# A change to a kernel

A Trainium2 kernel in raw Bass. Each change is traced through the code before it is run; then its result is given, and at the end why.

## The inputs

From the reference program:

~~~python
D_MODEL = 1024
BATCH = 1
SEQ = 512
DEPTH = 2
CTX_LEN = 256
GRID_W = 64
N_EVEN = (DEPTH + 1) // 2
N_ODD = DEPTH // 2
EPS = 1e-6
D_FOURIER = D_MODEL // 2
N_FOURIER_GROUPS = 4
FOURIER_GROUP_DIM = D_FOURIER // N_FOURIER_GROUPS
D_HYENA = D_MODEL // 2
HYENA_EMB_DIM = 33
HYENA_BANDS = (HYENA_EMB_DIM - 1) // 2
HYENA_FILTER_WIDTH = 64
HYENA_TARGET = 1e-2
HYENA_FAST_DECAY_PCT = 0.3
HYENA_SLOW_DECAY_PCT = 1.5
HYENA_MIN_DECAY = math.log(HYENA_TARGET) / HYENA_FAST_DECAY_PCT
HYENA_MAX_DECAY = math.log(HYENA_TARGET) / HYENA_SLOW_DECAY_PCT
MLA_HEADS = 16
Q_LORA_RANK = 256
KV_LORA_RANK = 128
QK_NOPE_DIM = 64
QK_ROPE_DIM = 32
V_HEAD_DIM = 64
QK_HEAD_DIM = QK_NOPE_DIM + QK_ROPE_DIM
ROPE_THETA = 10000.0
Q_BLOCK = 128
D_FF = 2816
N_MEM = 256
DA_HEADS = 4
DA_HEAD_DIM = 64
DA_V_DIM = 2 * DA_HEAD_DIM
DA_WIDTH = DA_HEADS * DA_V_DIM
HG_HEADS = 4
HG_DK = 128
HG_DV = 128
HG_WIDTH = HG_HEADS * HG_DV
HG_CHUNK = 64
HG_MIN_FORGET = 1e-20
MX_HEADS = 4
CONV_W = 3
def setup_inputs(seed=0):
    out = dict(first_inputs(seed))
    for name, value in second_inputs(seed + 1).items():
        if name != "x":
            out[name + "_2"] = value
    return out
def setup_inputs(seed=0):
    import zlib
    import numpy as np
    out = dict(_drawn_inputs(seed))
    spreads = {}
    factors = {'ctx': 3.252,
     'norm1': 7.996,
     'norm2': 33.733,
     'b_mod': 3.244,
     'ffn_conv_b': 64.0,
     'hy_conv_b': 8.0,
     'hy_filt_b1': 8.0,
     'hy_filt_b2': 8.0,
     'hy_filt_b3': 8.0,
     'hy_freq': 8.0,
     'mla_q_a_norm': 63.108,
     'mla_kv_a_norm': 64.0,
     'mla_q_norm': 58.258,
     'mla_k_norm': 64.0,
     'da_lambda_2': 3.129,
     'da_norm_g_2': 33.149,
     'hg_lb_fwd_2': 8.0,
     'hg_lb_bwd_2': 8.0,
     'hg_norm_g_2': 29.293,
     'conv_b_2': 6.651,
     'mem_2': 4.727,
     'w_mem_kv_2': 4.661}
    for name, (base, spread) in spreads.items():
        noise = np.random.default_rng([zlib.crc32(name.encode()), seed]).standard_normal(out[name].shape)
        drawn = base * np.exp(spread * noise) if base else spread * noise
        out[name] = __import__('jax').numpy.asarray(drawn.astype(out[name].dtype))
    for name, factor in factors.items():
        out[name] = (out[name] * factor).astype(out[name].dtype)
    return out
~~~

## The kernel

This version passes the check below. Parts that the changes do not touch are left out, as marked.

~~~python
import math
from contextlib import ExitStack
from functools import partial
from itertools import chain, count
import numpy as np
import concourse.bass as bass
from concourse import mybir
ALU = mybir.AluOpType
ACT = mybir.ActivationFunctionType
AX = mybir.AxisListType.X
F32 = mybir.dt.float32
F32R = mybir.dt.float32r
# ... lines 13 to 15 left out
S = 512
# ... lines 17 to 28 left out
FRONT = 3
# ... lines 30 to 53 left out
    def at(self, *key):
        if not Steps.counted:
            return self.sem, self.value.get(key, 0)
        return self.sem, self.value[key]
# ... lines 58 to 110 left out
        before = self.former[key]
# ... lines 112 to 146 left out
class Ring:
# ... lines 148 to 171 left out
    def ask(self, upto):
        while self.asked < min(upto, len(self.splits)):
            src, n = self.splits[self.asked]
            for key, tile in self.carried.get(self.asked, ()):
                if key[1] == 2 * FRONT:
# ... lines 177 to 188 left out
        at = self.beside.setdefault(self.n, [])
        if name not in at:
            at.append(name)
    def ap(self, r):
        src, parts, n = self.order[r]
        return self.tile[0:parts, self.slot[r], 0:n]
# ... lines 195 to 210 left out
        self.last, self.kt = units[-1][0], units[-1][2]
class Linear:
    def __init__(self, ring, name):
        self.ring, self.name, self.groups = ring, name, []
# ... lines 215 to 238 left out
def program(nc, dr, out):
    ctx = ExitStack()
    with ctx:
# ... lines 242 to 247 left out
        ringt = sb("ring", [128, SLOTS, SLOT])
# ... lines 249 to 259 left out
        T = sb("T", [128, NT, 512])
# ... lines 261 to 275 left out
        ring = Ring(ringt, [sem(f"ring{i}_landed") for i in range(SLOTS)])
# ... lines 277 to 283 left out
        sv = works["seven"]
# ... lines 285 to 291 left out
        def buf(off, *dims):
            n = 1
            for d in dims:
                n *= d
            assert off + n <= ARENA, (off, n)
            a = AR[:, off:off + n]
            if len(dims) == 2:
                a = a.rearrange("p (a b) -> p a b", a=dims[0])
            elif len(dims) == 3:
                a = a.rearrange("p (a b c) -> p a b c", a=dims[0], b=dims[1])
            return a
# ... lines 303 to 310 left out
        def ffn_plan(name, wname, dname, i, nst):
            sizes = [6, 6, 5, 5] if nst == 2 else [11, 11]
            L = Linear(ring, name)
            L.sizes, L.bounds, L.nst, L.i = sizes, [sum(sizes[:p]) for p in range(len(sizes) + 1)], nst, i
# ... lines 315 to 323 left out
        def seven_plan(name, wname, dname, i):
            L = Linear(ring, name)
            L.sizes, L.nst, L.i, L.slots = [3, 4, 5, 5, 5], 1, i, 10
            L.bounds = [sum(L.sizes[:p]) for p in range(len(L.sizes) + 1)]
            up, down = dr[wname][i], dr[dname][i]
            L.rows(up, 0, 2 * FRONT, 8, kind="up")
            L.unit, L.downs, L.down_last = {}, {}, []
            def made(kind, j, n, loads=()):
                p = L.unit[kind, j] = len(ring.splits)
                ring.splits.append((None, n))
                ring.made[p] = (L, kind, j)
                if loads:
                    ring.carried[p] = [((L.name, x), up[x]) for j_ in loads for x in (2 * j_, 2 * j_ + 1)]
            rows = [(x, n) for x in range(len(L.sizes)) for n in range(8)]
            def some(at, n):
                for _ in range(n):
                    x, row = rows.pop(0)
                    L.rows(down, row, row + 1, L.sizes[x], per=6, k0=L.bounds[x], kind=x)
                    L.downs.setdefault(at, []).append(L.groups[-1])
                    if row == 7:
                        L.down_last.append(L.groups[-1].last)
            after = dict(zip(range(4, 22), (2, 2, 2, 2, 2, 2, 2, 1, 1, 2, 2, 2, 1, 1, 1, 1, 1, 1)))
            for j in range(FRONT, FT + 1):
                if j < FT:
                    made("11", j, 512, range(j, j + 2) if j == FRONT else range(j + 1, min(j + 2, FT)))
                if j > FRONT:
                    made("3 12", j - 1, 1024)
                if j < FT:
                    made("1 2", j, 1024)
                else:
                    some("between", 1)
                if j > FRONT:
                    made("4 22", j - 1, 1024)
                some(j, after.get(j, 0))
            some("end", len(rows))
            return L
        L_in = Linear(ring, "fh_in").rows(dr["fh_w_in"], 0, 2, 8)
        L_in.rows(dr["fh_w_in"], 4, 16, 8).rows(dr["fh_w_in"], 2, 4, 8)
        L_out = Linear(ring, "fh_out").rows(dr["fh_w_out"], 0, 8, 8)
        L_ffn0 = ffn_plan("ffn0", "ffn_w_up", "ffn_w_down", 0, 2)
        L_a = Linear(ring, "mla_a").rows(dr["mla_w_a"], 0, 3, 8)
        L_o = Linear(ring, "mla_o").rows(dr["mla_w_o"], 0, 8, 8)
        L_ffn1 = ffn_plan("ffn1", "ffn_w_up", "ffn_w_down", 1, 1)
        L_tok, L_mq, L_hg, L_hv, L_mix, L_ffb = [], [], [], [], [], []
        for l_ in range(2):
            t_ = Linear(ring, f"tok{l_}")
            for c_ in range(3):
                t_.group(c_, chunk("w_in_tok", l_, c_))
            L_tok.append(t_)
            L_mq.append(Linear(ring, f"mq{l_}").rows(dr["w_in_feat"][l_], 12, 16, 8))
            L_hg.append(Linear(ring, f"hg{l_}").rows(dr["w_in_feat"][l_], 0, 12, 8))
            t_ = Linear(ring, f"hv{l_}")
            for c_ in (3, 4):
                t_.group(c_, chunk("w_in_tok", l_, c_))
            L_hv.append(t_)
            L_mix.append(Linear(ring, f"mix{l_}").crossed(dr["w_out"][l_], 2, 12, 6).rows(dr["w_out"][l_], 2, 8, 12, per=6))
# ... lines 380 to 387 stand in the diff
                return ring.ap(r), ring.landed(r)
            L, kind, j = ring.made[p]
            gate, val = raw_tiles(L, j)
            if kind == "11":
                return ring.ap(gate)[:, 0:512], ring.landed(gate)
# ... lines 393 to 399 stand in the diff
                return ring.frees(ring.place.get(p, 0), steps, "low", p)
            up = steps.up("low", p)
            L, kind, j = ring.made[p]
            if kind in ("3 12", "4 22"):
                ring.frees_too(raw_tiles(L, j)[kind == "4 22"], steps)
            return up
        def low_done(p):
            return (split.v if p in in_vector else split.g).at("low", p)
        def rest_v(dve, p):
            n = ring.splits[p][1]
            dve.wait_ge(*split.a.at("high", p))
            dve.tensor_tensor(WL[:, p % SPLITS, 0:n], unit_source(p)[0], WH[:, p % SPLITS, 0:n],
                              ALU.subtract).then_inc(*low_up(split.v, p))
        def cast_to(act, upto):
            while ring.cast <= min(upto, len(ring.splits) - 1):
                p = ring.cast
                ring.cast += 1
                n = ring.splits[p][1]
                src, ready = unit_source(p)
                act.wait_ge(*ready)
                if p >= SPLITS:
                    act.wait_ge(*split.pe.at("used", p - SPLITS))
                act.copy(WH[:, p % SPLITS, 0:n], src).then_inc(*split.a.up("high", p))
        def rest_to(pool, upto):
            while ring.rest <= min(upto, len(ring.splits) - 1):
                p = ring.rest
                ring.rest += 1
                if p in in_vector:
                    continue
                n = ring.splits[p][1]
                pool.wait_ge(*split.a.at("high", p))
                pool.tensor_tensor(WL[:, p % SPLITS, 0:n], unit_source(p)[0], WH[:, p % SPLITS, 0:n],
                                   ALU.subtract).then_inc(*low_up(split.g, p))
        def pair_pe(pe, L, ins, pair):
            last_of(pair_pieces_pe(pe, L, ins, pair))
        def pair_pieces_pe(pe, L, ins, pair):
            opened = []
            for g in pair:
                streams = ins(g)
                (p, k0, k1), = g.units
                assert ring.next() == p and (k0, k1) == (0, g.kt)
                opened.append((g, streams, [bank.take(L.name, g.key, i) for i in range(len(streams))], p))
            for k in range(pair[0].kt):
                c = slice(k * 128, k * 128 + 128)
                for g, streams, bs, p in opened:
                    if k == 0:
                        pe.wait_ge(*low_done(p))
                    for i, (get, N, ready) in enumerate(streams):
                        o = PS[bs[i]][:, 0:N]
                        if k == 0:
                            pe.wait_ge(*bank.free(L.name, g.key, i))
# ... lines 451 to 460 left out
        def unit_pe(pe, L, g, unit, streams, bs, order=None):
# ... lines 462 to 499 left out
        def linear_pe(pe, L, ins, beside=None, groups=None, front=0):
# ... lines 501 to 694 left out
        def first_sums_pe(pe, name, N, r):
            b = bank.take("sum", name)
            pe.wait_ge(*bank.free("sum", name))
            pe.wait_ge(*nm.v.at("first", name, 7))
            pe.matmul(PS[b][:, 0:N], ones[:, :], T[:, r, 0:N], True, True).then_inc(*nm.pe.up("total", name))
        def totals_pe(pe, sums, beside):
            b = bank.take("sum", sums[0])
            pe.wait_ge(*bank.free("sum", sums[0]))
# ... lines 703 to 721 left out
                pool.tensor_copy(T[:, acc, 0:N], src).then_inc(*nm.g.up("add", name, k))
            else:
                pool.wait_ge(*nm.g.at("add", name, k - 1))
                pool.tensor_tensor(T[:, acc, 0:N], T[:, acc, 0:N], src, ALU.add).then_inc(*nm.g.up("add", name, k))
# ... lines 726 to 730 left out
        def whole_pe(pe, name, N, at, shared=None):
# ... lines 732 to 739 left out
        def root_v(dve, name, N, DD, r, eps):
            dve.wait_ge(*nm.pe.at("total", name))
            dve.tensor_scalar(T[:, r, 0:N], ps("sum", name)[:, 0:N], 1.0 / DD, eps, ALU.mult,
                              ALU.add).then_inc(*bank.emptied(("sum", name), nm.v, "ms", name))
# ... lines 744 to 830 left out
        def norm_v(dve, name, sts, c0, n):
            q, w = sts[0], sum(x.N for x in sts) // 4
# ... lines 833 to 836 left out
        def norm_a(act, name, sts, c0, n):
            root_a(act, sts[0].name, sum(x.N for x in sts) // 4, 0)
# ... lines 839 to 852 left out
        def ln_pe(pe, q, done):
            name = q.name
            mean, first, second = (bank.take(x, name) for x in ("mean", "first", "sum"))
            for x in ("mean", "first", "sum"):
# ... lines 857 to 872 left out
        def spread_v(dve, q):
# ... lines 874 to 876 left out
            dve.scalar_tensor_tensor(t, ps("sum", q.name)[:, 0:128], 1.0 / D, T[:, 2, 0:128], ALU.mult,
                                     ALU.subtract).then_inc(*bank.emptied(("sum", q.name), nm.v))
# ... lines 879 to 1057 left out
        def turn_u_pe(pe, s):
            L, LT = LEN[s]
            pe.wait_ge(*lin.v.at("in end"))
# ... lines 1061 to 1066 left out
        def tables_pe(pe):
# ... lines 1068 to 1073 left out
            pe.wait_ge(*lin.a.at("in end"))
# ... lines 1075 to 1460 left out
        def ffn_pe(pe, L, ready, beside=None):
# ... lines 1462 to 1468 left out
        def ffn_a(act, L, cw, cb, val_conv, down_a, end=lambda: None, beside=iter(())):
            slots = 8 if L.nst == 2 else 12
            for x, g in enumerate(L.groups):
# ... lines 1472 to 1478 left out
                n, val = nn // 2, nn % 2
                if val == 0 or val_conv:
                    for s in range(L.nst):
                        N = (S, SC)[s]
                        d = T[:, 2 + n % 2, 0:N] if val else gate_tile(L, n, s, val_conv)
# ... lines 1484 to 1487 left out
                        conv_a(act, fw.a, (L.name, nn, s), d, ps(L.name, g.key, s)[:, 0:N], cw(1, n + FT * val),
                               cb(n + FT * val))
                cast_to(act, g.last + 3)
                for s in range(L.nst):
                    d = gate_tile(L, n, s, val_conv)
                    if val == 0:
# ... lines 1494 to 1501 left out
            end()
            cast_to(act, g.last + 3)
        def ffn_v(dve, L, cw, val_conv, down_v, beside=iter(())):
            for x, g in enumerate(L.groups):
# ... lines 1506 to 1511 left out
                n, val = nn // 2, nn % 2
                for s in range(L.nst):
                    N = (S, SC)[s]
                    key, d = (L.name, g.key, s), gate_tile(L, n, s, val_conv)
                    if val == 0:
# ... lines 1517 to 1529 left out
                for s in range(L.nst):
                    if val:
# ... lines 1532 to 1535 left out
        def ffn_g(pool, L, down_g, end=lambda: None):
# ... lines 1537 to 1540 left out
            end()
# ... lines 1542 to 1544 left out
        def ffn1_v(dve, L, beside=iter(())):
# ... lines 1546 to 1548 left out
        def ffn1_a(act, L, sums, beside=iter(())):
# ... lines 1550 to 1559 left out
        def last_ffn_a(act, L, q, cw, cb, val_conv, beside=iter(())):
# ... lines 1561 to 1926 left out
        def lat_sum_v(dve, i):
# ... lines 1928 to 1931 left out
            dve.reciprocal(s8[:, 5:6], s8[:, 5:6]).then_inc(*att.v.up("sum", i))
        def lat_scale_g(pool, i):
            pool.wait_ge(*att.v.at("sum", i))
# ... lines 1935 to 1992 left out
        def latent(heads, last_mod, front, turn, back, values, high, banks=lambda: None, end=lambda i: None):
# ... lines 1994 to 1999 left out
            for i in range(71):
# ... lines 2001 to 2013 left out
                end(i)
# ... lines 2015 to 2064 left out
        def latent_v(dve):
# ... lines 2066 to 2068 left out
            def end(i):
# ... lines 2070 to 2077 left out
            latent(lambda n: heads_v(dve, n), latent_mods_v(dve), Nothing(), Nothing(), back, values, high, end=end)
# ... lines 2079 to 2109 left out
        class Attention:
            def __init__(self, name, q, keys, vals, scale, o, wdt, P, PT, ready):
                self.name, self.q, self.keys, self.vals, self.scale, self.o = name, q, keys, vals, scale, o
                self.wdt, self.P, self.PT, self.ready = wdt, P, PT, ready
                self.nk = sum(x.shape[1] for x in keys(0)) // 128
# ... lines 2115 to 2204 left out
        def ln_a(act, q, between=lambda: None, casts=0):
            parts_a(act, q.name, [q], True)
            between()
            kept_a(act, q.name, [q], casts)
# ... lines 2209 to 2341 left out
        def mem_keys_pe(pe, l, between):
            for n in range(4):
                if n == 1:
                    between()
# ... lines 2346 to 2353 left out
        def mem_values_pe(pe, l, between):
            for k, _ in enumerate(mem_value_pieces_pe(pe, l, [bank.take("mv", l, t) for t in range(2)])):
                if k == 1:
                    between()
# ... lines 2358 to 2370 left out
        def mem_keys_a(act, l):
            for n in range(4):
                act.wait_ge(*mem.pe.at("mk", l, n))
                act.copy(mk[:, n, :], ps("mk", l, n)[:, 0:SC]).then_inc(*bank.emptied(("mk", l, n), mem.a, "mk", l, n))
# ... lines 2375 to 2564 left out
        def units_at(l, at):
            first, last = sum(HV_TILES[:at]), sum(HV_TILES[:at + 1])
# ... lines 2567 to 2592 left out
        def hv_v(dve, l, at):
# ... lines 2594 to 2598 left out
            for p in begun:
                rest_v(dve, p + 2)
# ... lines 2601 to 2802 left out
                m = pe.transpose(PS[b][:, t * 128:t * 128 + 128], MIX[k // 4][:, t, k % 4 * 128:k % 4 * 128 + 128],
                                 ident[:, :])
            m.then_inc(*trn.pe.up("mix", l, k))
        def mix_high_a(act, l, k):
            if k < 4:
                act.wait_ge(*hg.pe.at("far", l, 3, 1))
            elif k < 8:
                act.wait_ge(*hg.v.at("K", l, 5, 3))
                act.wait_ge(*hg.g.at("Q", l, 5, 3))
            else:
                act.wait_ge(*hg.v.at("mix", l, 3))
            act.wait_ge(*trn.pe.at("mix", l, k))
            act.copy(mixed(k)[0], ps("mix", l, k)[:, :]).then_inc(*trn.a.up("mix", l, k))
        def mix_low_v(dve, l, k):
            dve.wait_ge(*trn.a.at("mix", l, k))
            dve.tensor_tensor(mixed(k)[1], ps("mix", l, k)[:, :], mixed(k)[0],
                              ALU.subtract).then_inc(*bank.emptied(("mix", l, k), trn.v, "mix", l, k))
        def mix_pe(pe, l):
            L, streams = L_mix[l], [(mixed, S, lambda k: [trn.v.at("mix", l, k)])]
            two = [(g, [bank.take(L.name, g.key, 0)]) for g in L.groups[0:2]]
            for g, bs in two:
                unit_pe(pe, L, g, g.units[0], streams, bs, (4, 5, 0, 1, 2, 3))
            for k in range(8, 12):
                mix_turn_pe(pe, l, k)
            for g, bs in two:
                unit_pe(pe, L, g, g.units[1], streams, bs)
            if l == 0:
                ring.here("mem1")
            linear_pe(pe, L, lambda g: streams, groups=L.groups[2:])
        def mix_a(act, l, q):
            cast_to(act, L_mix[l].groups[0].units[0][0] + 2)
            for k in range(8, 12):
                mix_high_a(act, l, k)
            for g in L_mix[l].groups:
                cast_to(act, g.last + 2)
                ln_sums_a(act, q, g.key, lin.v.at("res", L_mix[l].name, g.key, 0))
            mean_a(act, q)
            cast_to(act, g.last + 3)
        def mix_v(dve, l, kept):
            for k in range(8, 12):
                mix_low_v(dve, l, k)
            for g in L_mix[l].groups:
                plus_v(dve, L_mix[l], g, g.key, True, kept)
        def mix_g(pool, l, q):
            rest_to(pool, L_mix[l].groups[0].units[0][0] + 2)
            for g in L_mix[l].groups:
                rest_to(pool, g.last + 2)
                ln_sums_g(pool, q, g.key, lin.v.at("res", L_mix[l].name, g.key, 0))
            ln_g(pool, q)
            rest_to(pool, g.last + 3)
        BLOCKS = X[:, :, :].rearrange("p a (h b) -> p (a h) b", h=2)
        RAWF = buf(6144, 4, 1024)
# ... lines 2855 to 2861 stand in the diff
                    dve.tensor_tensor(XL[k][:, :, :], raw_form(k, 0, 4).rearrange("p (a b) -> p a b", a=4), XH[k][:, :, :],
                                      ALU.subtract).then_inc(*sv.v.up("low forms", q.name, k))
                    return
                for f in (0, 2):
                    dve.tensor_tensor(XL[k + f // 2][:, :, :], raw_form(k, f, 2).rearrange("p (a b) -> p a b", a=2),
                                      XH[k][:, f:f + 2, :], ALU.subtract).then_inc(
                        *(sv.v.up("low forms", q.name, k) if f else sv.v.up()))
            for k in range(4):
                dve.wait_ge(*nm.a.at("kept", q.name, k + 4))
                b12, b21, b22 = BLOCKS[:, 2 * k + 1, :], BLOCKS[:, 2 * k + 8, :], BLOCKS[:, 2 * k + 9, :]
                dve.tensor_tensor(raw_form(k, F1, 2).rearrange("p (a b) -> p a b", a=2), BLOCKS[:, 2 * k:2 * k + 10:9, :],
                                  b12.unsqueeze(1).to_broadcast([128, 2, 256]), ALU.subtract).then_inc(*sv.v.up())
                dve.wait_ge(*sv.v.now())
                dve.scalar_tensor_tensor(raw_form(k, F2S), raw_form(k, F1), -1.0, b22, ALU.mult,
                                         ALU.subtract).then_inc(*sv.v.up())
                dve.wait_ge(*sv.v.now())
# ... lines 2878 to 2883 stand in the diff
            act.copy(XH[k][:, :, :].rearrange("p a b -> p (a b)"), raw_form(k, 0, 4)).then_inc(
                *sv.a.up("forms", q.name, k))
        def block_of(r, c):
            return lambda k: (HX[:, k + 4 * r, 0, c * 256:c * 256 + 256], HX[:, k + 4 * r, 1, c * 256:c * 256 + 256])
        def form_of(f):
            return lambda k: (XH[k][:, f, :], XL[k][:, f, :] if k < 3 else XL[3 + f // 2][:, f % 2, :])
        def product_pe(pe, p, at, out, x, ready=None, opens=None):
            for k in range(4):
                c = slice(at + k * 128, at + k * 128 + 128)
                high, low = WH[:, p % SPLITS, c], WL[:, p % SPLITS, c]
                xh, xl = x(k)
                if ready is not None:
                    for done in ready(k):
                        pe.wait_ge(*done)
                if k == 0 and opens == "whole bank":
                    pe.matmul(out[0], high, HX[:, 0, 0, :], True, False)
                else:
                    pe.matmul(out[1], high, xh, k == 0 and opens == "half", False)
                pe.matmul(out[1], high, xl, False, False)
                m = pe.matmul(out[1], low, xh, False, k == 3)
            return m
        def left(b):
            return PS[b][:, :], PS[b][:, 0:256]
        def right(b):
            return PS[b][:, :], PS[b][:, 256:512]
        def seven_pe(pe, L, q, ready):
            name = L.name
            def formed(k):
                return [sv.v.at("low forms", q.name, k)]
            def begin(kind, j):
                p = L.unit[kind, j]
                assert ring.next() == p
                pe.wait_ge(*low_done(p))
                return p
            def down(g):
                o = L.bounds[g.key[0]]
                streams = [(lambda k: hidden(L, o + k, 0), S, lambda k: [fw.v.at("low", name, o + k, 0)])]
                bs = [bank.take(name, g.key, 0)]
                for unit in g.units:
                    unit_pe(pe, L, g, unit, streams, bs)
            ups = [g for g in L.groups if g.key[0] == "up"]
            linear_pe(pe, L, lambda g: [(hx, S, ready)], groups=ups, front=2)
            bank.claim("gate", 3)
            bank.claim("val", 2)
            bank.claim("five", 1)
            A, B, C = {}, {}, {}
            for i in range(FRONT, FT + 1):
                j = i - 1
                if i < FT:
                    A[i], B[i] = bank.take_in("gate", "gate", name, i), bank.take_in("val", "val", name, i)
                    C[i] = bank.take_in("five", "five", name, i)
                    p = begin("11", i)
                    if i < FRONT + 2:
                        pe.wait_ge(*bank.free("val", name, i))
                        pe.matmul(PS[B[i]][:, :], WH[:, p % SPLITS, 0:128], HX[:, 0, 0, :], True, True)
                    pe.wait_ge(*bank.free("gate", name, i))
                    product_pe(pe, p, 0, left(A[i]), block_of(0, 0), None, "whole bank").then_inc(*split.pe.up("used", p))
                if j >= FRONT:
# ... lines 2942 to 2953 left out
                else:
                    for g in L.downs["between"]:
                        down(g)
                if j >= FRONT:
# ... lines 2958 to 2961 left out
                for g in L.downs.get(i, ()):
                    down(g)
            for pool in ("five", "val", "gate"):
                bank.release(pool)
            for g in L.downs["end"]:
                down(g)
        def gate_bank(L, i):
            return ps("gate", L.name, i)
        def val_bank(L, i):
            return ps("val", L.name, i)
        def five(i):
            return T[:, 6, i % 2 * 256:i % 2 * 256 + 256]
        def seven_a(act, L, cw, cb, qf, q):
            name = L.name
            def high(n):
# ... lines 2977 to 2980 left out
                src = T[:, n % 2, :] if n < FRONT else gate_bank(L, n)[:, :]
# ... lines 2982 to 2990 left out
            def center(n, val):
                g = L.groups[2 * n + val]
# ... lines 2993 to 2995 left out
                conv_a(act, fw.a, (name, 2 * n + val, 0), T[:, 2 * val + n % 2, :], ps(name, g.key, 0)[:, :],
                       cw(1, n + FT * val), cb(n + FT * val))
# ... lines 2998 to 3001 left out
            form_a(act, qf, 0)
            form_a(act, qf, 1)
            cast_to(act, first + 3)
            form_a(act, qf, 2)
            form_a(act, qf, 3)
# ... lines 3007 to 3010 left out
            for n in range(1, FRONT):
# ... lines 3012 to 3016 left out
            for i in range(FRONT, FT + 1):
# ... lines 3018 to 3020 left out
                if i < FT:
                    act.wait_ge(*used("11", i))
                    if i >= FRONT + 2:
                        act.wait_ge(*bank.free("val", name, i))
# ... lines 3025 to 3027 left out
                if j >= FRONT:
# ... lines 3029 to 3031 left out
                if i < FT:
                    act.wait_ge(*sv.pe.at("product 5", name, i))
                    if i >= FRONT + 2:
                        act.wait_ge(*sv.v.at("five both", name, i - 2))
                    act.copy(five(i), ps("five", name, i)[:, 0:256]).then_inc(
                        *bank.emptied(("five", name, i), sv.a, "copy 5", name, i))
                    act.wait_ge(*used("1 2", i))
                    act.copy(gate_bank(L, i)[:, 256:512], val_bank(L, i)[:, 256:512]).then_inc(
                        *sv.a.up("copy 2", name, i))
                    cast_to(act, L.unit["1 2", i] + 3)
                else:
                    for g in L.downs["between"]:
                        down(g)
                if j >= FRONT:
                    act.wait_ge(*sv.pe.at("product 3", name, j))
                    act.wait_ge(*fw.v.at("low", name, j - 2, 0))
                    conv_a(act, fw.a, (name, 2 * j, 0), T[:, j % 2, :], gate_bank(L, j)[:, :], cw(1, j), cb(j))
                    cast_to(act, L.unit["4 22", j] + 3)
                    act.wait_ge(*used("4 22", j))
                    act.wait_ge(*sv.v.at("five both", name, j))
                    conv_a(act, fw.a, (name, 2 * j + 1, 0), T[:, 2 + j % 2, :], val_bank(L, j)[:, :], cw(1, FT + j),
                           cb(FT + j))
                    act.wait_ge(*fw.v.at("conv", name, 2 * j, 0))
                    act.activation(gate_bank(L, j)[:, :], T[:, j % 2, :], ACT.Silu).then_inc(
                        *fw.a.up("silu", name, j, 0))
                for g in L.downs.get(i, ()):
                    down(g)
            high(FT - 1)
            for g in L.downs["end"]:
                cast_to(act, g.last + 2)
                if is_final(L, g):
                    ln_sums_a(act, q, g.key[1], lin.v.at("res", name, g.key, 0))
            mean_a(act, q)
            cast_to(act, g.last + 3)
        def seven_v(dve, L, cw, qf, down_v):
            name = L.name
            def taps(n, val, src, key, d):
                dve.wait_ge(*fw.a.at("conv", name, 2 * n + val, 0))
                dve.scalar_tensor_tensor(d[:, 1:S], src[:, 0:S - 1], cw(0, FT * val + n), d[:, 1:S], ALU.mult,
                                         ALU.add).then_inc(*fw.v.up())
                dve.wait_ge(*fw.v.now())
                up = fw.v.up("conv", name, 2 * n + val, 0) if key is None else bank.emptied(
                    key, fw.v, "conv", name, 2 * n + val, 0)
                dve.scalar_tensor_tensor(d[:, 0:S - 1], src[:, 1:S], cw(2, FT * val + n), d[:, 0:S - 1], ALU.mult,
                                         ALU.add).then_inc(*up)
            def low(n):
                hi, lo = hidden(L, n, 0)
                dve.wait_ge(*fw.a.at("high", name, n, 0))
                if n < FRONT:
                    dve.tensor_tensor(lo, T[:, n % 2, :], hi, ALU.subtract).then_inc(*fw.v.up("low", name, n, 0))
                else:
                    dve.tensor_tensor(lo, gate_bank(L, n)[:, :], hi, ALU.subtract).then_inc(
                        *bank.emptied(("gate", name, n), fw.v, "low", name, n, 0))
# ... lines 3085 to 3095 stand in the diff
                dve.wait_ge(*low_done(L.unit["11", j]))
# ... lines 3097 to 3106 stand in the diff
                    taps(n, val, ps(*key), key, T[:, 2 * val + n % 2, :])
# ... lines 3108 to 3114 stand in the diff
                    *fw.v.up("gated", name, n, 0))
                if 1 <= n < FRONT - 1:
                    low(n - 1)
            for i in range(FRONT, FT + 1):
                j = i - 1
                if FRONT < i < FT:
                    rest_v(dve, L.unit["1 2", i])
                low(i - 2)
                if j >= FRONT:
                    dve.wait_ge(*sv.a.at("copy 3", name, j))
                    dve.wait_ge(*sv.a.at("copy 5", name, j))
                    dve.tensor_tensor(val_bank(L, j)[:, 256:512], val_bank(L, j)[:, 256:512], five(j), ALU.add).then_inc(
                        *sv.v.up("five both", name, j))
                if FRONT < i < FT:
                    sums_3_4(i)
                if FRONT + 1 < i + 1 < FT:
                    sums_1_2(i + 1)
                if i < FT:
                    dve.wait_ge(*sv.a.at("copy 2", name, i))
                    dve.wait_ge(*sv.a.at("copy 5", name, i))
                    dve.tensor_tensor(gate_bank(L, i)[:, 256:512], gate_bank(L, i)[:, 256:512], five(i),
                                      ALU.add).then_inc(*sv.v.up("five right", name, i))
                else:
                    for g in L.downs["between"]:
                        down_v(dve, L, g)
                if j >= FRONT:
                    taps(j, 0, gate_bank(L, j), None, T[:, j % 2, :])
                    taps(j, 1, val_bank(L, j), ("val", name, j), T[:, 2 + j % 2, :])
                    dve.wait_ge(*fw.v.now())
                    dve.wait_ge(*fw.a.at("silu", name, j, 0))
                    dve.scalar_tensor_tensor(gate_bank(L, j)[:, :], T[:, 2 + j % 2, :], -1.0, gate_bank(L, j)[:, :],
                                             ALU.mult, ALU.mult).then_inc(*fw.v.up("gated", name, j, 0))
# ... lines 3147 to 3153 stand in the diff
                rest_to(pool, g.last + 2)
                if is_final(L, g):
                    ln_sums_g(pool, q, g.key[1], lin.v.at("res", L.name, g.key, 0))
            ln_g(pool, q)
            rest_to(pool, g.last + 3)
        def ffb_v(dve, l, kept):
            def down(dve, L, g):
                plus_v(dve, L, g, g.key[1], g.key[0] == 0, kept)
            seven_v(dve, L_ffb[l], lambda j, n: col("conv_w_2", 132 * l + 44 * j + n), ln_1[l], down)
        def ffb_a(act, l):
            seven_a(act, L_ffb[l], lambda j, n: col("conv_w_2", 132 * l + 44 * j + n),
                    lambda n: col("conv_b_2", 44 * l + n), ln_1[l], ln_2[l])
        ln_in = ln_stream("ln_in", "ln_in_g_2", "ln_in_b_2", 0)
        ln_1 = [ln_stream(f"ln1_{l}", "ln1_g_2", "ln1_b_2", 8 * l) for l in range(2)]
        ln_2 = [ln_stream(f"ln2_{l}", "ln2_g_2", "ln2_b_2", 8 * l) for l in range(2)]
        ins_of = [ln_in, ln_2[0]]
        def tensor(pe):
            pe.wait_ge(*lds["ident"])
            pe.wait_ge(*st0.g.at("ones"))
            side = adaln_pe(pe, range(0, 4))
            next(side)
            next(side)
            for s, name in enumerate(("n0x", "n0c")):
                first_sums_pe(pe, name, (S, SC)[s], s)
            next(side)
            ring.ask(2)
            last_of(side)
            ring.ask(SPLITS)
            ring.here("inputs")
            in_pe(pe, beside_each(filter_pe(pe), asked_pe("in", 4), columns_pe("in", 4, 1)))
            side = adaln_pe(pe, MIXER_CHUNKS, True)
            mixer_pe(pe, side)
            out_pe(pe)
            sts = mod_streams("n1", 0, 3, "norm2")
            ffn_pe(pe, L_ffn0, lambda s: parts_done("n1", sts, s), beside_each(asked_pe("late", 0), columns_pe("ffn0", 1, 1)))
            norm_pe(pe, ["n2x", "n2c"], 16)
            low_rank_pe(pe)
            latent_pe(pe)
            mla_out_pe(pe)
            ring.here("mem0")
            sts = mod_streams("n3", 1, 3, "norm2")[0:1]
            ffn_pe(pe, L_ffn1, lambda s: parts_done("n3", sts, s))
            ln_pe(pe, ln_in, lin.v.at("res", L_ffn1.name, L_ffn1.groups[-1].key, 0))
            mem_keys_pe(pe, 0, lambda: whole_pe(pe, ln_in.name, S, 0))
            for l in range(2):
                ready = parts_done(ins_of[l].name, [ins_of[l]], 0, True)
                tok_pe(pe, l, ready)
                bank.claim("ds", 4)
                bank.claim("mq", 2)
                diff(lambda stage, i: da_pe(pe, l, stage, i), mem_pe(pe, l, ready), (4, 3, 0), PIECES[l])
                bank.release("ds")
# ... lines 3205 to 3216 left out
                ln_pe(pe, ln_1[l], lin.v.at("res", L_mix[l].name, 7, 0))
                if l == 0:
                    mem_keys_pe(pe, 1, lambda: whole_pe(pe, ln_1[0].name, S, 0))
                else:
                    whole_pe(pe, ln_1[1].name, S, 0)
                ready1 = parts_done(ln_1[l].name, [ln_1[l]], 0, True)
                seven_pe(pe, L_ffb[l], ln_1[l], ready1)
                ln_pe(pe, ln_2[l], lin.v.at("res", L_ffb[l].name, L_ffb[l].groups[-1].key, 0))
# ... lines 3225 to 3227 left out
        def vector(dve):
            dve.wait_ge(*lds["pv"])
            for l in range(2):
                b = pv[:, PCOLS["conv_b_2"] + 44 * l + FT + FRONT:PCOLS["conv_b_2"] + 44 * l + 2 * FT]
# ... lines 3232 to 3247 left out
            lin.v.mark("in end")
# ... lines 3249 to 3264 left out
            for l in range(2):
# ... lines 3266 to 3275 left out
                ln_v(dve, ln_1[l])
                ffb_v(dve, l, ln_1[l].name)
                if l == 0:
                    ln_v(dve, ln_2[l])
            spread_v(dve, ln_2[1])
            dve.wait_ge(*nm.pe.at("whole", ln_2[1].name))
            for k in range(8):
                dve.wait_ge(*(nm.v if k < OFF else nm.g).at("off", ln_2[1].name, k))
                up = nm.v.up("last", k) if k < 7 else bank.emptied(("whole", ln_2[1].name), nm.v, "last", k)
                dve.scalar_tensor_tensor(X[:, k, :], X[:, k, :], col("ln2_g_2", 8 + k), ps("whole", ln_2[1].name)[:, :],
                                         ALU.mult, ALU.mult).then_inc(*up)
        def scalar(act):
            act.wait_ge(*lds["pv"])
            act.wait_ge(*st0.g.at("zero"))
            act.activation(cs[:, :, 0], pv[:, PCOLS["c"]:PCOLS["c"] + 8], ACT.Silu).then_inc(*mod.a.up())
            act.activation(cs[:, :, 1], pv[:, PCOLS["c_ctx"]:PCOLS["c_ctx"] + 8], ACT.Silu).then_inc(*mod.a.up("cond"))
            act.wait_ge(*lds["x"])
            first_sums_a(act, "n0x", lambda k: X[:, k, :], S, 0)
            act.wait_ge(*lds["cx"])
            act.wait_ge(*nm.v.at("first", "n0x", 7))
            first_sums_a(act, "n0c", lambda k: CX[:, k, :], SC, 1)
            sts = mod_streams("n0", 0, 0, "norm1")
            side = adaln_a(act, range(0, 4))
            next(side)
            next(side)
            for q in sts:
                root_a(act, q.name, q.N, q.r)
            next(side)
            cast_to(act, 1)
            last_of(side)
            parts_a(act, "n0", sts)
            cast_to(act, SPLITS - 1)
            in_a(act, beside_each(filter_a(act), cond_a(act, "in", 5)))
            lin.a.mark("in end")
            side = adaln_a(act, MIXER_CHUNKS)
            mixer_a(act, side)
            out_a(act)
            norm_a(act, "n1", mod_streams("n1", 0, 3, "norm2"), 10, 2)
            ffn1_a(act, L_ffn0, ["n2x", "n2c"], cond_a(act, "late", 1))
            norm_a(act, "n2", mod_streams("n2", 1, 0, "norm1"), 16, 2)
            low_rank_a(act)
            latent_a(act)
            mla_out_a(act)
            norm_a(act, "n3", mod_streams("n3", 1, 3, "norm2")[0:1], 22, 2)
            last_ffn_a(act, L_ffn1, ln_in, lambda j, n: col("ffn_conv_w", 66 + 22 * j + n),
                       lambda n: col("ffn_conv_b", 22 + n), False)
            ln_a(act, ln_in, lambda: mem_keys_a(act, 0))
            for l in range(2):
                tok_a(act, l)
                diff(lambda stage, i: da_a(act, l, stage, i), mem_a(act, l), (4, 3, 1), filled(l))
                A = mem_attention(l)
                memory(lambda stage, i: (Nothing(), exp_a, turn_a, Nothing())[stage](act, A, i), recur_casts_a(act, l))
                recur_in_a(act, l)
                recurrence(lambda at: hv_a(act, l, at), lambda h: equal_a(act, l, h), lambda lev, h: level_a(act, l, lev, h),
# ... lines 3330 to 3336 stand in the diff
            for k in range(8):
                act.wait_ge(*nm.v.at("last", k))
                act.activation(X[:, k, :], X[:, k, :], ACT.Identity, bias=col("ln2_b_2", 8 + k)).then_inc(
                    *nm.a.up("last", k))
        def gpsimd(pool):
            pool.memset(cs[:, :, :], 0.0).then_inc(*st0.g.up("zero"))
            pool.memset(ones[:, :], 1.0).then_inc(*st0.g.up("ones"))
            rest_to(pool, 1)
            parts_g(pool, "n0", mod_streams("n0", 0, 0, "norm1"))
            rest_to(pool, SPLITS - 1)
            in_g(pool)
            mixer_g(pool)
            out_g(pool)
            parts_g(pool, "n1", mod_streams("n1", 0, 3, "norm2"))
            ffn1_g(pool, L_ffn0, ["n2x", "n2c"])
            parts_g(pool, "n2", mod_streams("n2", 1, 0, "norm1"))
            low_rank_g(pool)
            latent_g(pool)
            mla_out_g(pool)
            parts_g(pool, "n3", mod_streams("n3", 1, 3, "norm2")[0:1])
            last_ffn_g(pool, L_ffn1, ln_in)
            for l in range(2):
                tok_g(pool, l)
                for g in L_mq[l].groups:
                    rest_to(pool, g.last + 2)
                rest_to(pool, g.last + 3)
                recur_in_g(pool, l)
                none_ = Nothing()
                recurrence(none_, none_, lambda lev, h: level_g(pool, l, lev, h), none_, none_, lambda h: iter(()), none_)
                mix_g(pool, l, ln_1[l])
                seven_g(pool, L_ffb[l], ln_1[l], ln_2[l])
        def sync(sp):
            sp.dma_start(pv[:, :], dr["pv"]).then_inc(*lds["pv"])
            sp.dma_start(ident[:, :], dr["ident"]).then_inc(*lds["ident"])
            sp.dma_start(X[:, :, :], dr["xT"]).then_inc(*lds["x"])
            sp.dma_start(CX[:, :, :], dr["ctxT"]).then_inc(*lds["cx"])
            sp.dma_start(buf(20480, 640).bitcast(I32), dr["masks"]).then_inc(*lds["masks"])
            for r in range(len(ring.order) + 1):
                for name in ring.beside.get(r, ()):
                    if name == "inputs":
                        sp.dma_start(rows[:, :], dr["rows"]).then_inc(*lds["rows"])
                        sp.dma_start(sm[:, 64:68].bitcast(I32), dr["pos"]).then_inc(*lds["pos"])
                        sp.dma_start(sm[:, 68:76], dr["invf2"]).then_inc(*lds["invf"])
                        sp.dma_start(zin[0:33, :], dr["zT"]).then_inc(*lds["z"])
                        sp.dma_start(wf[0:64, :], dr["filt_w"]).then_inc(*lds["fw"])
                        sp.dma_start(tabs, dr["rope1f"].rearrange("p (a b) -> p a b", a=4)).then_inc(*lds["rope"])
                    elif name == "cond in":
                        sp.wait_ge(*nm.a.at("high", "n0", 15))
                        sp.wait_ge(*nm.v.at("low", "n0", 14))
                        sp.wait_ge(*nm.g.at("low", "n0", 15))
                        sp.dma_start(cond["in"], dr["cond"].rearrange("p (a b) -> p a b", a=2)).then_inc(*lds["cond in"])
                    elif name == "cond late":
# ... lines 3389 to 3446 left out
    for L in (S, SC):
# ... lines 3448 to 3461 left out
    for s_, L in enumerate((S, SC)):
# ... lines 3463 to 3557 left out
~~~

## The check

Each version is built for the chip and then run in the instruction-level simulator with its race detector on. The run must end, and the outputs must be finite and agree with the reference within bounds. A version can fail by a data race, a semaphore race, a deadlock, NaN or inf, wrong values, a read of memory that it has not written, or a refusal by the build. The simulator fills memory that was never written with NaN and refuses most reads of bytes that still belong to an earlier tile.

## Change 1, to the kernel above

~~~diff
--- before.py
+++ after.py
@@ -380,8 +380,12 @@
             L_ffb.append(seven_plan(f"ffb{l_}", "w_up", "w_down", l_))
         in_vector = {p + 2 for t_ in L_hv for g_ in t_.groups for p, _, _ in g_.units}
         in_vector |= {p for p, (_, kind, _) in ring.made.items() if kind == "1 2"}
+        in_vector |= {g_.last for t_ in L_ffb for g_ in (*t_.groups[3:5], *t_.groups[-8:])}
         def raw_tiles(L, j):
             return ring.named.get((L.name, 2 * j), 0), ring.named.get((L.name, 2 * j + 1), 0)
+        early_sums = buf(5120, 2, 512)
+        def sums_at(j):
+            return early_sums if j == FRONT + 1 else T[:, 4:6, :]
         def unit_source(p):
             if p not in ring.made:
                 r = ring.place.get(p, 0)
@@ -393,7 +397,7 @@
             if kind == "3 12":
                 return ring.ap(gate), sv.v.at("sum 4", L.name, j)
             if kind == "1 2":
-                return T[:, 4:6, :].rearrange("p a b -> p (a b)"), sv.v.at("sum 2", L.name, j)
+                return sums_at(j).rearrange("p a b -> p (a b)"), sv.v.at("sum 2", L.name, j)
             return ring.ap(val), sv.v.at("sum 4", L.name, j)
         def low_up(steps, p):
             if p not in ring.made:
@@ -2855,7 +2859,7 @@
         F1, F3, F2S, F4 = range(4)
         def raw_form(k, f, n=1):
             return RAWF[:, k, f * 256:(f + n) * 256]
-        def forms_v(dve, q):
+        def forms_v(dve, q, between):
             def low(k):
                 dve.wait_ge(*sv.a.at("forms", q.name, k))
                 if k < 3:
@@ -2878,6 +2882,8 @@
                 dve.scalar_tensor_tensor(raw_form(k, F4), raw_form(k, F2S), -1.0, b21, ALU.mult,
                                          ALU.subtract).then_inc(*sv.v.up("forms", q.name, k))
             for k in range(4):
+                if k == 2:
+                    between()
                 low(k)
         def form_a(act, q, k):
             act.wait_ge(*sv.v.at("forms", q.name, k))
@@ -3085,11 +3091,12 @@
             def sums_1_2(j):
                 gate, val = raw_tiles(L, j)
                 dve.wait_ge(*ring.landed(val))
-                dve.tensor_tensor(T[:, 4, :], ring.ap(val)[:, 0:512], ring.ap(val)[:, 512:1024], ALU.add).then_inc(
+                one, two = sums_at(j)[:, 0, :], sums_at(j)[:, 1, :]
+                dve.tensor_tensor(one, ring.ap(val)[:, 0:512], ring.ap(val)[:, 512:1024], ALU.add).then_inc(
                     *sv.v.up("sum 1", name, j))
                 dve.wait_ge(*ring.landed(gate))
                 dve.wait_ge(*sv.v.at("sum 1", name, j))
-                dve.tensor_tensor(T[:, 5, :], T[:, 4, :], ring.ap(gate)[:, 0:512], ALU.add).then_inc(
+                dve.tensor_tensor(two, one, ring.ap(gate)[:, 0:512], ALU.add).then_inc(
                     *sv.v.up("sum 2", name, j))
             def sums_3_4(j):
                 gate, val = raw_tiles(L, j)
@@ -3097,10 +3104,11 @@
                 dve.tensor_tensor(ring.ap(gate)[:, 0:512], ring.ap(gate)[:, 0:512], ring.ap(val)[:, 0:512],
                                   ALU.add).then_inc(*sv.v.up("sum 3", name, j))
                 dve.wait_ge(*sv.v.at("sum 3", name, j))
-                dve.tensor_tensor(ring.ap(val)[:, 0:512], T[:, 5, :], ring.ap(gate)[:, 512:1024],
+                dve.tensor_tensor(ring.ap(val)[:, 0:512], sums_at(j)[:, 1, :], ring.ap(gate)[:, 512:1024],
                                   ALU.add).then_inc(*sv.v.up("sum 4", name, j))
             sums_1_2(FRONT)
-            forms_v(dve, qf)
+            forms_v(dve, qf, lambda: (rest_v(dve, L.groups[3].last), rest_v(dve, L.groups[4].last)))
+            sums_1_2(FRONT + 1)
             for n in range(FRONT):
                 for val in range(2):
                     key = (name, ("up", 2 * n + val), 0)
@@ -3108,7 +3116,6 @@
                     if n == FRONT - 1 and not val:
                         rest_v(dve, L.unit["1 2", FRONT])
                         sums_3_4(FRONT)
-                        sums_1_2(FRONT + 1)
                 dve.wait_ge(*fw.v.now())
                 dve.wait_ge(*fw.a.at("silu", name, n, 0))
                 dve.tensor_tensor(T[:, n % 2, :], T[:, n % 2, :], T[:, 2 + n % 2, :], ALU.mult).then_inc(
@@ -3147,7 +3154,10 @@
                 for g in L.downs.get(i, ()):
                     down_v(dve, L, g)
             low(FT - 1)
-            for g in L.downs["end"]:
+            end = L.downs["end"]
+            for x, g in enumerate(end):
+                if x + 2 < len(end):
+                    rest_v(dve, end[x + 2].last)
                 down_v(dve, L, g)
         def seven_g(pool, L, qf, q):
             for g in L.downs["end"]:
@@ -3330,7 +3340,7 @@
                            lambda h: far_a(act, l, h), lambda h: recur_out_a(act, l, h),
                            lambda h: finish_a(act, l, h), lambda k: mix_high_a(act, l, k))
                 mix_a(act, l, ln_1[l])
-                ln_a(act, ln_1[l], (lambda: mem_keys_a(act, 1)) if l == 0 else lambda: None)
+                ln_a(act, ln_1[l], (lambda: mem_keys_a(act, 1)) if l == 0 else lambda: None, l)
                 ffb_a(act, l)
                 if l == 0:
                     ln_a(act, ln_2[l], lambda: mem_values_a(act, 1))
~~~

### Trace

1. The hunks, in order.
   - `in_vector` gains the `.last` unit of up groups 3 and 4 and of the final eight groups of each `L_ffb`.
   - `early_sums = buf(5120, 2, 512)` covers arena columns 5120 to 6143. `sums_at(j)` picks it for j = 4 and `T[:, 4:6, :]` otherwise.
   - `unit_source` reads "1 2" units through `sums_at`.
   - `forms_v` takes `between`, called before `low(2)`.
   - `sums_1_2` and `sums_3_4` use `sums_at`.
   - `seven_v` passes two `rest_v` calls as `between`, and moves `sums_1_2(FRONT + 1)` ahead of the taps loop.
   - The "end" loop of `seven_v` gains `rest_v(dve, end[x + 2].last)`.
   - `ln_a` for `ln_1[l]` gets `casts = l`.

2. Space and overlap of `early_sums`. `RAWF = buf(6144, 4, 1024)` starts where the new region ends, so these two do not overlap. 5120 + 1024 = 6144 is far below RAWF's end at 10240, so the assert in `buf` holds. Other tenants of columns 5120 to 6143 (`hidden`, attention buffers) stand in lines left out, so their absence cannot be shown.

3. Use of `early_sums` by name. For j = 4, `one` is written, then `wait_ge(*sv.v.at("sum 1", name, j))`, then `two` is written from `one`. `unit_source` for ("1 2", 4) waits "sum 2" and ACT's copy reads both halves; `rest_v(dve, L.unit["1 2", 4])` at i = 4 waits "high". `sums_3_4(4)` reads `sums_at(4)[:, 1, :]`. All four readers agree on the name. The operands are SBUF tensors on all 128 partitions, legal for VectorE.

4. Does the first write of `T[:, 4:6, :]` after j = 3 come too early? With `FRONT` = 3, `sums_1_2(5)` runs at i = 4 through `if FRONT + 1 < i + 1 < FT`. By then `rest_v(L.unit["1 2", 3])` has waited ACT's "high" for that unit, so ACT's read is complete. The other readers, `rest_v` and `sums_3_4(3)`, are on the same queue, and VectorE waits for its own "sum 3" in `sums_3_4(4)`, which is issued after them and before `sums_1_2(5)`. `sums_1_2(4)` no longer touches T, so its move relaxes that hazard. Closed.

5. Does the moved `sums_1_2(4)` hang on its loads? It waits `ring.landed` of raw tiles 8 and 9, which ("11", 3) carries through `range(j, j + 2)`. These follow six up tiles in the ring. Whether their slots are free depends on `SLOTS` and on `ask`, both partly left out. The up tiles are freed by "low" steps of Pool, or of VectorE for groups 3 and 4, whose `rest_v` calls precede. No cycle is printed; the point stays open at low weight.

6. Does `between` hang? `rest_v(dve, L.groups[4].last)` waits for ACT's cast of up unit 4, before `low(2)` and `low(3)`. ACT runs `form_a` 0 and 1, `cast_to(act, first + 3)`, then `form_a` 2 and 3. Those wait on "forms" 2 and 3, which `forms_v` signals in the loop that finishes before any `low`. So ACT does not wait on the pending `low(2)`. The cast of unit 4 then needs `split.pe.at("used", p - SPLITS)`, an earlier up unit or an older one. The up products read `hx` under `ready`, not the "low forms". Several of ACT's lines here are left out, but no printed wait closes a cycle.

7. Ownership of groups 3 and 4. `L.rows(up, 0, 2 * FRONT, 8, kind="up")` makes six groups with indices 0 to 5. `groups[3:5]` matches the two `rest_v` calls. Pool skips both by `if p in in_vector: continue`, and `low_done` points PE at `split.v`. One writer each. Closed.

8. Ownership in the "end" loop: how many groups does `L.downs["end"]` hold? There are `len(L.sizes)` × 8 = 5 × 8 = 40 down rows. The `after` tuple has 18 entries for j = 4 to 21: seven 2s = 14, two 1s = 2, three 2s = 6, six 1s = 6, in total 28. At j = 3 `after.get` gives 0. At j = 22 one row goes to "between" and `after.get(22, 0)` is 0. So 28 + 1 = 29 rows are placed and `some("end", len(rows))` takes 11: three of size index 3 (rows 5, 6, 7) and eight of size index 4. Each `L.rows(down, row, row + 1, …, per=6)` covers at most five tiles, hence one unit per row.

9. Trips of the new loop. `end` has indices 0 to 10.
   - x = 0: `rest_v(dve, end[2].last)`.
   - x = 1: `end[3]`.
   - x = 5: `end[7]`.
   - x = 8: `end[10]`.
   - x = 9 and 10: none, by `if x + 2 < len(end)`.

   VectorE thus makes the rests of `end[2]` to `end[10]`, nine units. But `t_.groups[-8:]` is `end[3]` to `end[10]`, eight units. Unit p = `end[2].last` (size index 3, row 7) is made by VectorE and is not in `in_vector`. Its other possible entries are the `L_hv` units plus 2, the made "1 2" units and the units of up groups 3 and 4. None covers it: it is a plain down unit, and the `L_hv` units plus 2 reach no further than `L_mix`.

10. Does Pool also make it? `seven_g` opens with `for g in L.downs["end"]: rest_to(pool, g.last + 2)`. The first trip has g = `end[0]`; the end units follow one another, so `g.last + 2` is `end[2].last`. With p absent from `in_vector`, Pool issues `pool.tensor_tensor(WL[:, p % SPLITS, 0:n], …)` with n the same.

11. Is there any order between the two writes? VectorE's waits `split.a.at("high", p)` and increments through `low_up(split.v, p)`. Pool's waits the same value and increments through `low_up(split.g, p)`. Neither waits on the other's step. Both engines become ready from one ACT increment and write the same 128 partitions of `WL[:, p % SPLITS, 0:n]`. The Trainium skill's architecture page says that engines run in parallel and meet only through semaphores. The shared SBUF port may delay one of them, but that is arbitration, not a semaphore order. The bytes are equal, which makes wrong values unlikely, yet the accesses remain unordered.

12. PE adds a second unordered pair. `low_done(p)` chooses `split.v if p in in_vector else split.g`, so PE waits only for Pool's copy of p. VectorE's write to the same `WL` slot may overlap PE's read of it as stationary operand. `low_up` also calls `ring.frees(ring.place.get(p, 0), steps, "low", p)` twice for one slot, with two different steps. The body of `frees` is left out, so whether it keeps one or both is not shown. If it keeps one, the next load may overwrite the raw tile under the other engine's read.

13. Does the run reach this point? `rest_v` at x = 0 needs ACT's cast of `end[2].last`, which `cast_to(act, g.last + 2)` with g = `end[0]` issues after `high(FT - 1)`. VectorE issued `low(FT - 1)` just before and has no unmet need of its own here. Later trips keep the same distance, ACT at x casting `end[x + 2]`. No stall appears in the printed lines.

14. `casts = l`. `ln_a` already has the parameter and hands it to `kept_a`, whose body is left out. For l = 0 the value equals the default. For l = 1 its effect is not visible.

15. Weighing. The doubled owner of `end[2].last` occurs in layer 0 on every schedule, since both writes hang on the same single wait and nothing links them. The unseen tenants of columns 5120 to 6143 and the unseen ring waits are only possible faults. The forecast is a data race on `WL[:, p % SPLITS, …]` between VectorE and Pool, with PE's read of that slot exposed as well.

Verdict before the run: it fails with a data race (chance of passing: 6 in 100).

### Result

The version failed with a data race.

~~~text
RaceCondition: Single-core race (core 0)
READ(ring) without proper synchronization with prior op WRITE(ring) that updates ring3_landed to 800, but this READ only waited on ring3_landed >= 784. The prior op is SDMA packets on HWDGE queue of SP (qSPDynamicHW) engines 0,1,2,3,4,5,6,7,8,9,10,11,12,13,14,15 (#469 on engine 0).
Prior Instruction I-963 :  SP DMACopy wait:S[split_gpsimd]>=324 out=[dt.float32@ring_set+3072:[[9216, 128], [1, 1024]]] in=[dt.float32@in_w_in_tok_set+2621440:[[1024, 128], [1, 1024]]] queue=qSPDynamicHW mode=Copy oob_is_err=True cce_op=AluOpType.bypass single_packet=False ant_dge_precooked=True  update:S[ring3_landed]+=16
Current Instruction I-23658 : DVE TensorTensor wait:S[split_scalar]>=353 out=[dt.float32r@WL_set+1024:[[3072, 128], [1, 640]]] in=[dt.float32@ring_set+3072:[[9216, 128], [1, 640]], dt.float32r@WH_set+1024:[[3072, 128], [1, 640]]] op=AluOpType.subtract  update:S[split_vector]++1
~~~

## Trying a fix

Steps 9 to 12 found it. The reader I-23658 is VectorE's 640-column rest of `end[2].last`; its tile landed at 784. I-963 refills it to 800 after Pool's rest alone, `split_gpsimd` 324. `groups[-8:]` misses that unit; ownership must match `rest_v`, so nine groups. `groups[3:5]` already matches.

~~~diff
--- before.py
+++ after.py
@@ -381,5 +381,5 @@
         in_vector = {p + 2 for t_ in L_hv for g_ in t_.groups for p, _, _ in g_.units}
         in_vector |= {p for p, (_, kind, _) in ring.made.items() if kind == "1 2"}
-        in_vector |= {g_.last for t_ in L_ffb for g_ in (*t_.groups[3:5], *t_.groups[-8:])}
+        in_vector |= {g_.last for t_ in L_ffb for g_ in (*t_.groups[3:5], *t_.groups[-9:])}
         def raw_tiles(L, j):
             return ring.named.get((L.name, 2 * j), 0), ring.named.get((L.name, 2 * j + 1), 0)
~~~

`groups[-9]` is `end[2]`, so Pool skips it, PE waits for `split.v`, and the refill follows VectorE's rest. All nine units that the loop makes then have one owner, in both layers. VectorE issues no new instruction, and the rest that PE and the refill now wait for stands at x = 0, ahead of every `down_v` of the end loop, so no new cycle appears. Layer 0 ran as far as its end loop; what remains is layer 1, where `casts` is 1 and unseen tenants of `early_sums` could still collide. Chance of passing: 88 in 100.

The patched version passed the check.

The patched version passed. By its code Pool no longer makes `end[2].last`, PE waits on VectorE's step and the refill follows it; it was not run on a chip. This cures the fault, adds no wait and gives up nothing of the change. The forecast's "what remains is layer 1" is too narrow: the rests of `end[3]` to `end[10]` in layer 0 were still ahead as well. No other printed place needs mending.

## Why change 1 failed

The rule, from the code: each unit's low half must be made by one engine, chosen by `in_vector`, because `low_done` follows that choice, while `ring.frees` is given the step of whichever engine makes the half. In the kernel before the change, the end loop of `seven_v` had no `rest_v`, so Pool alone made these halves.

A chip is exposed to harm: the Trainium skill's architecture page says engines meet only through semaphores, so VectorE could subtract from newly loaded weights and overwrite `WL`.

The trace in hindsight. Two sentences, in steps 11 and 13, are false, and neither bears on the verdict. Step 11 says that the bytes are equal: this holds only while both engines read the same raw tile, and the refill after Pool's step breaks it. Step 13 says that ACT's cast of `end[2].last` is issued after `high(FT - 1)`: the unit stands three after `L.unit["4 22", 21]`, so `cast_to(act, L.unit["4 22", j] + 3)` at j = 21 has issued it before, and the no-stall conclusion stands. Steps 8 to 10 decided it. The pair reported is not the `WL` pair that step 15 put first but the raw-tile pair that step 12 left open. The `WL` write pair of step 11 and PE's exposed read in step 12 come from the same extra maker, and the patched version has neither. Its pass also settles, for the simulator, the doubts of steps 2, 5, 6 and 14, which rested on left-out lines: arena tenants, ring waits, ACT's missing lines and `casts`.

To carry over. When a change moves work units from one engine to another, compare the units in the ownership set, which ones and how many, with the units the new loop issues: here a slice of the last eight against a lookahead of two over eleven.
